# A change to a kernel

A Trainium2 kernel in Tile. Each change is traced through the code before it is run; then its result is given, and at the end why.

## The inputs

From the reference program:

~~~python
D_MODEL = 1024
BATCH = 1
SEQ = 1024
DEPTH = 1
D_RNN = D_MODEL
RG_HEADS = 4
RG_BLOCK = D_RNN // RG_HEADS
RG_C = 8.0
CONV4_WIDTH = 4
D_CONV = D_MODEL
CONV3_WIDTH = 3
D_FF = ((8 * D_MODEL + 3 * 256 - 1) // (3 * 256)) * 256
PLE_DIM = 256
EPS = 1e-6
IN_SPLITS = (D_RNN, D_RNN, D_CONV, D_CONV, D_CONV, D_MODEL, D_MODEL)
W_IN = sum(IN_SPLITS)
IN_OFFSETS = tuple(int(v) for v in np.cumsum(IN_SPLITS)[:-1])
kernel_name = "hybrid_rglru_shortconv_block"
_drawn_inputs = setup_inputs
def setup_inputs(seed: int = 0) -> dict:
    key = jax.random.key(seed)
    ks = jax.random.split(key, 20)
    def nrm(k, shape, fan_in):
        return jax.random.normal(k, shape, jnp.float32) * (fan_in ** -0.5)
    def gain(k, shape):
        return 1.0 + 0.05 * jax.random.normal(k, shape, jnp.float32)
    def bias(k, shape):
        return 0.02 * jax.random.normal(k, shape, jnp.float32)
    x = jax.random.normal(ks[0], (BATCH, SEQ, D_MODEL), jnp.float32)
    p = jax.random.normal(ks[1], (DEPTH, BATCH, SEQ, PLE_DIM), jnp.float32)
    g_mix = gain(ks[2], (DEPTH, D_MODEL))
    w_in = nrm(ks[3], (DEPTH, D_MODEL, W_IN), D_MODEL)
    conv4_w = nrm(ks[4], (DEPTH, CONV4_WIDTH, D_RNN), CONV4_WIDTH)
    conv4_b = bias(ks[5], (DEPTH, D_RNN))
    w_rg_r = nrm(ks[6], (DEPTH, RG_HEADS, RG_BLOCK, RG_BLOCK), RG_BLOCK)
    b_rg_r = bias(ks[7], (DEPTH, RG_HEADS, RG_BLOCK))
    w_rg_i = nrm(ks[8], (DEPTH, RG_HEADS, RG_BLOCK, RG_BLOCK), RG_BLOCK)
    b_rg_i = bias(ks[9], (DEPTH, RG_HEADS, RG_BLOCK))
    a_c = jax.random.uniform(ks[10], (DEPTH, D_RNN), jnp.float32, minval=0.9, maxval=0.999)
    a0 = a_c ** (1.0 / RG_C)
    lru_lambda = jnp.log(a0) - jnp.log1p(-a0)
    conv3_w = nrm(ks[11], (DEPTH, CONV3_WIDTH, D_CONV), CONV3_WIDTH)
    w_out = nrm(ks[12], (DEPTH, D_MODEL, D_MODEL), D_MODEL)
    g_ffn = gain(ks[13], (DEPTH, D_MODEL))
    w_gate_up = nrm(ks[14], (DEPTH, D_MODEL, 2 * D_FF), D_MODEL)
    w_down = nrm(ks[15], (DEPTH, D_FF, D_MODEL), D_FF)
    g_ple = gain(ks[16], (DEPTH, D_MODEL))
    w_ple_gate = nrm(ks[17], (DEPTH, D_MODEL, D_MODEL), D_MODEL)
    w_ple = nrm(ks[18], (DEPTH, PLE_DIM, D_MODEL), PLE_DIM)
    g_final = gain(ks[19], (D_MODEL,))
    return {"x": x, "p": p, "g_mix": g_mix, "w_in": w_in, "conv4_w": conv4_w,
            "conv4_b": conv4_b, "w_rg_r": w_rg_r, "b_rg_r": b_rg_r, "w_rg_i": w_rg_i,
            "b_rg_i": b_rg_i, "lru_lambda": lru_lambda, "conv3_w": conv3_w, "w_out": w_out,
            "g_ffn": g_ffn, "w_gate_up": w_gate_up, "w_down": w_down, "g_ple": g_ple,
            "w_ple_gate": w_ple_gate, "w_ple": w_ple, "g_final": g_final}
def setup_inputs(seed=0):
    import zlib
    import numpy as np
    out = dict(_drawn_inputs(seed))
    spreads = {}
    factors = {'b_rg_r': 62.554, 'b_rg_i': 38.711, 'g_ple': 7.587}
    for name, (base, spread) in spreads.items():
        noise = np.random.default_rng([zlib.crc32(name.encode()), seed]).standard_normal(out[name].shape)
        drawn = base * np.exp(spread * noise) if base else spread * noise
        out[name] = __import__('jax').numpy.asarray(drawn.astype(out[name].dtype))
    for name, factor in factors.items():
        out[name] = (out[name] * factor).astype(out[name].dtype)
    return out
~~~

## The kernel

This version passes the check below.

~~~python
from contextlib import ExitStack, nullcontext
import numpy as np
import concourse.bass as bass
import concourse.tile as tile
from concourse import mybir
from concourse.masks import make_identity
from concourse._compat import with_exitstack
F32 = mybir.dt.float32
F32R = mybir.dt.float32r
BF16 = mybir.dt.bfloat16
AF = mybir.ActivationFunctionType
ALU = mybir.AluOpType
P = 128
T = 1024
D = 1024
H = 512
DFF = 2816
NF = DFF // P
EPS = 1e-6
LEAD = 4
C_W4, C_B4, C_BR, C_BI, C_LAM, C_W3, C_GM, C_GF, C_GP, NCST = 0, 32, 40, 48, 56, 64, 88, 96, 104, 112
RX, RY, CB, CC, CX, GR, GC = range(7)
SECTION_ORDER = (RX, CC, CX, CB, GC, GR, RY)
PAIRS = [(h, s) for h in range(4) for s in SECTION_ORDER]
@with_exitstack
def kernel_body(ctx, tc, x, pT, w_in, w_gu, w_rg, w_out, w_down, w_pg, w_ple, cst, g_fin, out):
    nc = tc.nc
    def pool(st, name, bufs):
        return st.enter_context(tc.tile_pool(name=name, bufs=bufs, reuse_waits="tile"))
    cp = ctx.enter_context(tc.tile_pool(name="cp", bufs=1))
    ops = ctx.enter_context(tc.tile_pool(name="ops", bufs=7))
    sm = ctx.enter_context(tc.tile_pool(name="sm", bufs=2))
    ctx.enter_context(tc.tile_pool(name="line", bufs=1)).tile([P, 80], F32, name="line")
    pp = ctx.enter_context(tc.tile_pool(name="pp", bufs=8, space=bass.MemoryType.PSUM))
    m_d = tc.dram_tile([D, T], F32, name="m_d")
    act_d = tc.dram_tile([DFF, T], F32, name="act_d")
    x2_d = tc.dram_tile([T, D], F32, name="x2_d")
    x3_d = tc.dram_tile([T, D], F32, name="x3_d")
    pe_d = tc.dram_tile([T, D], F32, name="pe_d")
    def bank(name):
        return pp.tile([P, H], F32, tag="ps", name=name)
    def sooner(n):
        return tc.high_priority(offset=n) if n else nullcontext()
    ident = cp.tile([P, P], F32, name="ident")
    make_identity(nc, ident)
    cs = cp.tile([P, NCST], F32, name="cs")
    negc = cp.tile([P, 8], F32, name="negc")
    posc = cp.tile([P, 8], F32, name="posc")
    def col(c):
        return cs[:, c:c + 1]
    def split(hi, lo, src):
        nc.scalar.copy(hi, src)
        nc.vector.tensor_sub(lo, src, hi.bitcast(F32))
    def op_of(pieces, name):
        t = ops.tile([P, 2, 4, H], F32R, tag="op", name=name)
        k = 0
        for q in pieces:
            n = q.shape[1]
            split(t[:, 0, k:k + n], t[:, 1, k:k + n], q)
            k += n
        return t
    def each(fn, out, a, b):
        for o, i, j in zip(out, a, b):
            fn(o, i, j)
        return out
    add, sub = nc.vector.tensor_add, nc.vector.tensor_sub
    def halves(t, nk=4):
        return [t[:, 0:2], t[:, 2:nk]]
    def mm(ps, lhs, rhs, first, last, start):
        for n, (i, j) in enumerate(((1, 0), (0, 1), (0, 0))):
            nc.tensor.matmul(ps, lhs(i), rhs(j), start=start and first and n == 0,
                             stop=last and n == 2, skip_group_check=not start)
    def squares(ss, n, piece, jp):
        junk = jp.tile([P, D], BF16, tag="junk", name="junk", bufs=1)
        nc.scalar.activation(junk[:, :piece.shape[1]], piece, AF.Square, accum_out=ss[:, n:n + 1])
    root = [None]
    def rstd(ss, nb):
        v = sm.tile([P, nb], F32, name="rv")
        total = ss[:, 0:nb]
        for n in range(nb, ss.shape[1], nb):
            add(v, total, ss[:, n:n + nb])
            total = v
        nc.vector.tensor_scalar(out=v, in0=total, scalar1=1.0 / D, scalar2=EPS, op0=ALU.mult, op1=ALU.add)
        s = sm.tile([P, nb], F32, name="rs")
        root[0] = nc.scalar.sqrt(s, v)
        y = sm.tile([P, nb], F32, name="ry")
        nc.vector.reciprocal(y, s)
        t = sm.tile([P, nb], F32, name="rt")
        nc.vector.tensor_mul(t, y, y)
        nc.vector.scalar_tensor_tensor(out=t, in0=t, scalar=-0.5, in1=v, op0=ALU.mult, op1=ALU.mult)
        z = sm.tile([P, nb], F32, name="rz")
        nc.vector.scalar_tensor_tensor(out=z, in0=t, scalar=1.5, in1=y, op0=ALU.add, op1=ALU.mult)
        return z
    def scale_rows(xt, y, spread):
        for b in range(4):
            if spread:
                nc.vector.tensor_scalar_mul(xt[b], xt[b], y[:, b:b + 1])
            else:
                nc.scalar.activation(xt[b], xt[b], AF.Copy, scale=y[:, b:b + 1])
    def transposed(xt, kk):
        ps = bank("tp")
        for b in range(4):
            nc.tensor.transpose(ps[:, b * P:(b + 1) * P], xt[b][:, kk * P:(kk + 1) * P], ident)
        return ps
    def norm_half(xt, ss, gc, piece, spread):
        scale_rows(xt, rstd(ss, 4), spread)
        quarters = []
        for kh in range(2):
            q = [piece(), piece()]
            for k in range(4):
                kk = 4 * kh + k
                ps = transposed(xt, kk)
                dst = q[k // 2][:, k % 2]
                if spread and k % 2:
                    nc.vector.tensor_scalar_mul(dst, ps, col(gc + kk))
                else:
                    nc.scalar.activation(dst, ps, AF.Copy, scale=col(gc + kk))
            quarters.append(q)
        return quarters
    def right_operands(r11, r21, xt, ss, gc, piece, held=0):
        o = [op_of(r11, "b11"), op_of(r21, "b21")]
        banks = [bank("X") for _ in range(held)]
        for t in banks:
            nc.vector.memset(t[:, 0:1], 0.0)
        scale_rows(xt, rstd(ss, 4), True)
        second = []
        for kh in range(2):
            q = [piece(), piece()]
            for k in range(4):
                kk = 4 * kh + k
                ps = transposed(xt, kk)
                t = r11[k // 2][:, k % 2]
                nc.vector.scalar_tensor_tensor(out=t, in0=ps, scalar=col(gc + kk), in1=t,
                                               op0=ALU.mult, op1=ALU.subtract)
                nc.scalar.activation(q[k // 2][:, k % 2], ps, AF.Copy, scale=col(gc + kk))
            second.append(q)
            o.append(op_of(r11, "t%d" % (kh + 1)))
        r12, r22 = second
        with tc.high_priority(offset=-160):
            t3 = op_of(each(sub, r12, r22, r12), "t3")
            o.append(op_of(r22, "b22"))
            o.append(t3)
            o.append(op_of(each(sub, r21, r21, r11), "t4"))
        return o, banks
    def stream_pools(st):
        return {n: pool(st, n, bufs) for n, bufs in (("w1", 4), ("w2", 4), ("ws", 2), ("wp", 5), ("ev", 4), ("e0", LEAD), ("wq", 2))}
    def stream(pools, srcs, hops, banks, take, pump=lambda: None, ahead=2, early=0):
        n_pairs = len(srcs)
        order = (1, 2, 6, 5, 7, 3, 4)
        lead = min(LEAD, n_pairs)
        seq = [(q, i) for q in range(lead) for i in (1, 2)]
        slots = []
        for q in range(n_pairs):
            base = 5 * q if q < lead else 5 * (lead - 1) + 7 * (q - lead + 1)
            slots += [(base + 2 * n, q, i) for n, i in enumerate(order) if n > 1 or q >= lead]
        seq += [(q, i) for _, q, i in sorted(slots)]
        parts, dma = {}, [None]
        def part(q, i, j):
            if (q, i, j) not in parts:
                t = pools["w%d" % i].tile([P, 4, P], F32, tag="w", name="part")
                dma[0] = nc.sync.dma_start(out=t, in_=srcs[q][i - 1][:, 4 * (j - 1):4 * j])
                parts[q, i, j] = t
            return parts[q, i, j]
        def source(q, i):
            if i < 3:
                s = part(q, 1, i)
                if q < lead:
                    del parts[q, 1, i]
                return (s,)
            if i == 6:
                a11, a12, a21, a22 = (part(q, *ij) for ij in ((1, 1), (1, 2), (2, 1), (2, 2)))
                s1 = parts[q, 0, 0] = pools["ws"].tile([P, 4, P], F32, tag="ws", name="s1")
                add(s1, a21, a22)
                sub(a21, a11, a21)
                sub(a11, s1, a11)
                sub(a12, a12, a11)
            return (parts.pop((q, *{6: (1, 1), 5: (0, 0), 7: (2, 1), 3: (1, 2), 4: (2, 2)}[i])),)
        def high(s, k):
            t = pools["wq" if k >= 2 * lead and k % 7 > 4 else "wp"].tile([P, 2, 4, P], F32R, tag="wop", name="wop")
            nc.scalar.copy(t[:, 0], s)
            return t, s
        def low(t, s):
            sub(t[:, 1], s, t[:, 0].bitcast(F32))
            return t
        ready = [list(seq), [], [], []]
        def advance(n):
            for j, (fn, by) in reversed(list(enumerate(((source, 2), (high, 1), (low, 0))))):
                k = n + ahead + by
                if 0 <= k < len(seq):
                    with sooner(200 if k < 2 * lead else 0):
                        ready[j + 1].append(fn(*ready[j][k], *((k,) if j == 1 else ())))
        def keep(ps, name):
            t = pools["ev"].tile([P, H], F32, tag="ev", name=name)
            with tc.high_priority(offset=200):
                nc.scalar.copy(t, ps)
            return t
        right = dict(zip((1, 2, 5, 6, 3, 7, 4), hops))
        for n in range(-ahead - 2, 0):
            advance(n)
        X, Y, s1, p5, u2 = {}, {}, {}, {}, {}
        for n, (q, i) in enumerate(seq):
            advance(n)
            w = ready[3][n]
            if i == 1:
                ps = X[q] = banks.pop(0) if banks else bank("X")
            elif i == 2:
                ps = bank("Z")
            elif i == 5:
                ps = Y[q] = bank("Y")
            else:
                ps = (Y if i == 3 else X)[q]
            r = right[i]
            with sooner(150 if n < early else 0):
                for k in range(4):
                    mm(ps, lambda s: w[:, s, k, :], lambda s: r[:, s, k, :], k == 0, k == 3, i in (1, 2, 5))
            if i == 1:
                s1[q] = keep(ps, "s1")
            elif i == 2:
                take(q)(0, 0, ps, s1.pop(q))
            elif i == 5:
                p5[q] = keep(ps, "p5")
            elif i == 6:
                u2[q] = keep(ps, "u2")
            elif i == 3:
                take(q)(0, 1, ps, u2.pop(q))
            elif i == 7:
                take(q)(1, 1, ps, p5.pop(q))
            else:
                take(q)(1, 0, ps, None)
            pump()
        return dma[0].ins
    def deferred(work=()):
        due, count = [], [0]
        def later(n, fn):
            if n:
                due.append((count[0] + n, fn))
            else:
                fn()
        def pump():
            count[0] += 1
            now = [fn for n, fn in due if n <= count[0]]
            due[:] = [(n, fn) for n, fn in due if n > count[0]]
            for fn in now:
                fn()
            if work and next(work[0], False) is False:
                work.pop(0)
        def flush():
            while due or work:
                pump()
        return later, pump, flush
    def outer(a, b, s1, nk, acc, after=lambda i: None, mid=lambda: None):
        def prep(i):
            if i == 1:
                return op_of(a[0, 0], "a11"), op_of(b[0, 0], "b11")
            if i == 2:
                return op_of(a[0, 1], "a12"), op_of(b[1, 0], "b21")
            if i == 5:
                each(add, s1, a[1, 0], a[1, 1])
                each(sub, b[0, 0], b[0, 1], b[0, 0])
                return op_of(s1, "s1"), op_of(b[0, 0], "t1")
            if i == 6:
                each(sub, a[1, 0], a[0, 0], a[1, 0])
                each(sub, a[0, 0], s1, a[0, 0])
                each(sub, b[0, 0], b[1, 1], b[0, 0])
                return op_of(a[0, 0], "s2"), op_of(b[0, 0], "t2")
            if i == 3:
                each(sub, a[0, 1], a[0, 1], a[0, 0])
                return op_of(a[0, 1], "s4"), op_of(b[1, 1], "b22")
            if i == 7:
                each(sub, b[0, 1], b[1, 1], b[0, 1])
                return op_of(a[1, 0], "s3"), op_of(b[0, 1], "t3")
            each(sub, b[1, 0], b[1, 0], b[0, 0])
            return op_of(a[1, 1], "a22"), op_of(b[1, 0], "t4")
        order = (1, 2, 5, 6, 3, 7, 4)
        gives = {1: (0, 0), 2: (0, 0), 5: (1, 1), 6: (0, 1), 3: (0, 1), 7: (1, 1), 4: (1, 0)}
        queue = [prep(1), prep(2)]
        X = [bank("X") for _ in range(4)]
        Y = None
        for n, i in enumerate(order):
            ao, bo = queue.pop(0)
            if 0 < n < 5:
                queue.append(prep(order[n + 2]))
            if i == 2:
                banks = [bank("Z") for _ in range(4)]
            elif i == 5:
                banks = Y = [bank("Y") for _ in range(4)]
            else:
                banks = Y if i == 3 else X
            for tb in range(4):
                for k in range(nk):
                    mm(banks[tb], lambda s: ao[:, s, k, tb * P:(tb + 1) * P], lambda s: bo[:, s, k, :],
                       k == 0, k == nk - 1, i in (1, 2, 5))
                with tc.high_priority(offset=250):
                    acc(gives[i][0] * 4 + tb, gives[i][1], banks[tb])
            after(i)
            if i == 1:
                mid()
                queue.append(prep(5))
    def load(pieces, src, r0, c0, eng=nc.sync):
        for q in pieces:
            n = q.shape[1]
            eng.dma_start(out=q, in_=src[r0:r0 + n * P, c0:c0 + H].rearrange("(k p) t -> p k t", p=P))
            r0 += n * P
    class Frame:
        def __init__(self, st, name, nq):
            self.pq = pool(st, name + "q", nq)
            self.pb = pool(st, name + "b", 4)
            self.pj = pool(st, name + "j", 1)
            self.pa = pool(st, name + "a", 4)
            self.pr = pool(st, name + "r", 4)
        def q(self, name, nk=4):
            return halves(self.pq.tile([P, 4, H], F32, tag="q", name=name), nk)
        def xs(self, name="xt"):
            return [(self.pa if b < 4 else self.pb).tile([P, D], F32, tag="x", name=name) for b in range(8)]
        def r(self):
            return self.pr.tile([P, 2, H], F32, tag="r", name="r")
        def r_late(self):
            return self.pa.tile([P, 2, H], F32, tag="x", name="r_late")
    def x_pieces():
        for half, dh in ((0, 0), (1, 1), (0, 1), (1, 0)):
            for b in range(4 * half, 4 * half + 4):
                yield b, dh
    def load_x(src, xt, part=None):
        for b, dh in x_pieces():
            nc.sync.dma_start(out=xt[b][:, dh * H:(dh + 1) * H], in_=src[b * P:(b + 1) * P, dh * H:(dh + 1) * H])
    def stats():
        return [sm.tile([P, 8], F32, name="ss") for _ in range(2)]
    def residual(xt, ss, fr, last, store):
        def acc(b, dh, ps):
            piece = xt[b][:, dh * H:(dh + 1) * H]
            add(piece, ps, piece)
        def after(i):
            if not last:
                return
            half, dh = {3: (0, 1), 7: (1, 1), 4: (1, 0)}.get(i, (None, None))
            if half is None:
                return
            if i == 3:
                for b in range(4):
                    squares(ss[0], b, xt[b][:, 0:H], fr.pj)
                    nc.sync.dma_start(out=store[b * P:(b + 1) * P, 0:H], in_=xt[b][:, 0:H])
            for b in range(4 * half, 4 * half + 4):
                piece = xt[b][:, dh * H:(dh + 1) * H]
                squares(ss[half], 4 * dh + b % 4, piece, fr.pj)
                nc.sync.dma_start(out=store[b * P:(b + 1) * P, dh * H:(dh + 1) * H], in_=piece)
        return acc, after
    with ExitStack() as st:
        fr = Frame(st, "p0", 5)
        warm = sm.tile([P, 1], F32, name="warm", bufs=1)
        nc.vector.memset(warm, 1.0)
        nc.scalar.sqrt(warm, warm)
        prow, wple = fr.q("prow"), fr.q("wple")
        pl, wl = (ops.tile([P, 2, 4, H], F32R, tag="op", name=n) for n in ("o_p", "o_wple"))
        for h in range(2):
            for k in range(2):
                for t, o, src in ((prow, pl, pT), (wple, wl, w_ple)):
                    nc.sync.dma_start(out=t[h][:, k], in_=src[k * P:(k + 1) * P, h * H:(h + 1) * H])
                    split(o[:, 0, 2 * h + k], o[:, 1, 2 * h + k], t[h][:, k])
        xt = fr.xs()
        for b in range(8):
            nc.sync.dma_start(out=xt[b], in_=x[b * P:(b + 1) * P, :])
            if b == 0:
                nc.sync.dma_start(out=cs, in_=cst)
        ss = stats()
        def ple(dh, tbs=range(8)):
            for tb in tbs:
                ps = bank("ple")
                c = (tb % 4) * P
                for k in range(2):
                    mm(ps, lambda s: pl[:, s, 2 * (tb // 4) + k, c:c + P], lambda s: wl[:, s, 2 * dh + k, :],
                       k == 0, k == 1, True)
                t = fr.pj.tile([P, H], F32, tag="peo", name="peo", bufs=2)
                (nc.vector.tensor_copy if dh == 0 and tb < 4 else nc.scalar.copy)(t, ps)
                nc.sync.dma_start(out=pe_d[tb * P:(tb + 1) * P, dh * H:(dh + 1) * H], in_=t)
        ple(0)
        ple(1, range(4))
        for b in range(4):
            squares(ss[0], b, xt[b], fr.pj)
        r11, r21 = norm_half(xt[0:4], ss[0][:, 0:4], C_GM, fr.r, True)
        ple(1, range(4, 8))
        for b in range(4):
            squares(ss[1], b, xt[4 + b], fr.pj)
        hops, banks = right_operands(r11, r21, xt[4:8], ss[1][:, 0:4], C_GM, fr.r_late)
    with ExitStack() as st:
        sp = stream_pools(st)
        wp = sp["wp"]
        zp = pool(st, "zp", 7)
        tp = pool(st, "tp", 6)
        store = {}
        def ztile(name, early=False):
            return (sp["e0"].tile([P, 544], F32, tag="z", name=name)[:, 0:H + 4] if early
                    else zp.tile([P, H + 4], F32, tag="z", name=name))
        def ttile(name):
            return tp.tile([P, H], F32, tag="t", name=name)
        def gathered(dst, psum, sb):
            with tc.high_priority(offset=200):
                if sb is None:
                    nc.scalar.copy(dst, psum)
                else:
                    add(dst, psum, sb)
        def halo(sec, h, blk, width):
            a, b = store[sec, h, blk, 0], store[sec, h, blk, 1]
            nc.vector.memset(a[:, 4 - width:4], 0.0)
            nc.vector.tensor_copy(b[:, 4 - width:4], a[:, H + 4 - width:H + 4])
        def both(sec, h, blk):
            return (sec, h, blk, 0) in store and (sec, h, blk, 1) in store
        def recurrence(h):
            prev = [None, None]
            for half in range(2):
                xc, xo, rw, raw, gates, a = [], [], [], [], {}, []
                for blk in range(2):
                    c = 2 * h + blk
                    t = ttile("xc")
                    nc.scalar.activation(t, store[RX, h, blk, half][:, 4:H + 4], AF.Identity,
                                         scale=col(C_W4 + 24 + c), bias=col(C_B4 + c))
                    xc.append(t)
                for g in range(2):
                    t = sp["w2"].tile([P, 2, 256], F32, tag="w", name="rg_raw")
                    nc.sync.dma_start(out=t, in_=w_rg[h][:, g])
                    raw.append(t)
                def gate_high(g):
                    t = wp.tile([P, 2, 2, 256], F32R, tag="wop", name="rg_w")
                    nc.scalar.copy(t[:, 0], raw[g])
                    rw.append(t)
                def gate_low(g):
                    sub(rw[g][:, 1], raw[g], rw[g][:, 0].bitcast(F32))
                def gate_mm(g):
                    for blk in range(2):
                        ps = gates[blk, g] = bank("rg")
                        for it in range(2):
                            mm(ps, lambda s: rw[g][:, s, it, blk * P:(blk + 1) * P], lambda s: xo[it][:, s],
                               it == 0, it == 1, True)
                def gate_out(g):
                    for blk in range(2):
                        t = ttile("gate")
                        nc.scalar.activation(t, gates[blk, g], AF.Sigmoid, bias=col((C_BR, C_BI)[g] + 2 * h + blk))
                        gates[blk, g] = t
                yield
                for blk in range(2):
                    c = 2 * h + blk
                    xr, t = store.pop((RX, h, blk, half)), xc[blk]
                    for k in (2, 1, 0):
                        nc.vector.scalar_tensor_tensor(out=t, in0=xr[:, k + 1:k + 1 + H], scalar=col(C_W4 + 8 * k + c),
                                                       in1=t, op0=ALU.mult, op1=ALU.add)
                gate_high(0)
                yield
                for blk in range(2):
                    t = wp.tile([P, 2, H], F32R, tag="wop", name="xo")
                    nc.scalar.copy(t[:, 0], xc[blk])
                    xo.append(t)
                gate_low(0)
                yield
                for blk in range(2):
                    sub(xo[blk][:, 1], xc[blk], xo[blk][:, 0].bitcast(F32))
                gate_high(1)
                yield
                gate_mm(0)
                gate_low(1)
                yield
                gate_out(0)
                gate_mm(1)
                yield
                gate_out(1)
                for blk in range(2):
                    c = 2 * h + blk
                    r = gates[blk, 0]
                    t = ttile("a")
                    nc.scalar.activation(t, r, AF.Exp, scale=negc[:, c:c + 1])
                    nc.scalar.activation(r, r, AF.Tanh, scale=posc[:, c:c + 1])
                    a.append(t)
                yield
                squared = [bank("m2"), bank("m2")]
                for blk in range(2):
                    nc.vector.tensor_mul(xc[blk], xc[blk], gates[blk, 1])
                    nc.scalar.activation(squared[blk], a[blk], AF.Square)
                yield
                for blk in range(2):
                    r = gates[blk, 0]
                    nc.vector.scalar_tensor_tensor(out=r, in0=squared[blk], scalar=1.0, in1=r,
                                                   op0=ALU.add, op1=ALU.mult)
                yield
                for blk in range(2):
                    nc.scalar.sqrt(gates[blk, 0], gates[blk, 0])
                yield
                for blk in range(2):
                    nc.vector.tensor_mul(xc[blk], xc[blk], gates[blk, 0])
                    hs = ztile("hs", True)[:, 0:H]
                    nc.vector.tensor_tensor_scan(out=hs, data0=a[blk], data1=xc[blk],
                                                 initial=0.0 if half == 0 else prev[blk][:, H - 1:H],
                                                 op0=ALU.mult, op1=ALU.add)
                    prev[blk] = hs
                    store["h", h, blk, half] = hs
                yield
        def softplus():
            lam = cs[:, C_LAM:C_LAM + 8]
            def tiny(name):
                return sm.tile([P, 8], F32, name=name, bufs=1)
            neg, e, s, q, w = tiny("neg"), tiny("e"), tiny("s"), tiny("q"), tiny("w")
            nc.vector.tensor_scalar_mul(neg, lam, -1.0)
            nc.vector.tensor_tensor(out=w, in0=neg, in1=lam, op=ALU.max)
            with tc.issue_after(root[0].ins):
                nc.scalar.activation(e, w, AF.Exp, scale=-1.0)
            nc.vector.tensor_scalar_add(q, e, 2.0)
            nc.vector.reciprocal(q, q)
            nc.vector.tensor_mul(s, e, q)
            nc.vector.tensor_mul(q, s, s)
            nc.vector.memset(w, 1.0 / 19)
            for n in (17, 15, 13, 11, 9, 7, 5, 3, 1):
                nc.vector.tensor_mul(w, w, q)
                nc.vector.tensor_scalar_add(w, w, 1.0 / n)
            nc.vector.tensor_mul(w, w, s)
            nc.vector.tensor_scalar_mul(w, w, 2.0)
            nc.vector.tensor_scalar_max(neg, neg, 0.0)
            nc.vector.tensor_add(w, w, neg)
            nc.vector.tensor_scalar_mul(posc, w, 8.0)
            nc.vector.tensor_scalar_mul(negc, w, -8.0)
        work = []
        later, pump, flush = deferred(work)
        def need(key):
            while key not in store:
                next(work[0])
            return store[key]
        def gate_v(h, blk, half):
            key = h, blk, half
            if ("v", *key) not in store:
                return
            v = store["v", *key]
            for sec in (CB, GC):
                if (sec, *key) in store:
                    nc.vector.tensor_mul(v, v, store.pop((sec, *key)))
        def taker(h, sec):
            def take(blk, half, psum, sb):
                key = (h, blk, half)
                if sec in (RX, CC):
                    t = store[sec, *key] = ztile("z", h == 0 and blk == half == 0)
                    gathered(t[:, 4:H + 4], psum, sb)
                    if sec == RX and both(RX, h, blk):
                        halo(RX, h, blk, 3)
                        if both(RX, h, 1 - blk):
                            if h == 0:
                                softplus()
                            work.append(recurrence(h))
                    return
                t = ztile("z", h == 0 and sec in SECTION_ORDER[:LEAD])[:, 0:H]
                fn = {RY: AF.Gelu_apprx_tanh, GR: AF.Sigmoid, GC: AF.Sigmoid}.get(sec)
                if fn is not None and sb is None:
                    nc.scalar.activation(t, psum, fn)
                else:
                    gathered(t, psum, sb)
                    if fn is not None:
                        later(1, lambda: nc.scalar.activation(t, t, fn))
                later(2 if fn is not None else 1, lambda: use(t, *key))
            def use(t, *key):
                h, blk, half = key
                if sec == CX:
                    c = store.pop((CC, *key))
                    nc.vector.tensor_mul(c[:, 4:H + 4], c[:, 4:H + 4], t)
                    store[CX, *key] = c
                    if both(CX, h, blk):
                        halo(CX, h, blk, 2)
                        later(1, lambda: conv3(h, blk, 0))
                        later(2, lambda: conv3(h, blk, 1))
                elif sec in (CB, GC):
                    store[sec, *key] = t
                    gate_v(*key)
                elif sec == GR:
                    hs = need(("h", *key))
                    store["g", *key] = t
                    nc.vector.tensor_mul(t, t, hs)
                else:
                    v = store.pop(("v", *key))
                    nc.vector.tensor_mul(t, t, store.pop(("g", *key)))
                    add(v, v, t)
                    r0 = (2 * h + blk) * P
                    nc.sync.dma_start(out=m_d[r0:r0 + P, half * H:(half + 1) * H], in_=v)
            return take
        def conv3(h, blk, half):
            c = 2 * h + blk
            s = store.pop((CX, h, blk, half))
            v = ztile("v")[:, 0:H]
            nc.scalar.activation(v, s[:, 4:H + 4], AF.Copy, scale=col(C_W3 + 16 + c))
            def rest():
                for k in (1, 0):
                    nc.vector.scalar_tensor_tensor(out=v, in0=s[:, k + 2:k + 2 + H], scalar=col(C_W3 + 8 * k + c),
                                                   in1=v, op0=ALU.mult, op1=ALU.add)
                store["v", h, blk, half] = v
                gate_v(h, blk, half)
            later(1, rest)
        loaded = stream(sp, [w_in[s * 4 + h] for h, s in PAIRS], hops, banks, lambda n: taker(*PAIRS[n]), pump=pump, early=1)
        flush()
    def raw_pair(name):
        t = ops.tile([P, 2, 4, H], F32, tag="op", name=name)
        return t
    with ExitStack() as st:
        fr = Frame(st, "p2", 5)
        r1 = raw_pair("a11b11")
        a = {(0, 0): halves(r1[:, 0])}
        b = {(0, 0): halves(r1[:, 1])}
        with tc.issue_after(loaded):
            load(a[0, 0], m_d, 0, 0)
            load(b[0, 0], w_out, 0, 0)
        a[0, 1], b[1, 0] = fr.q("a12"), fr.q("b21")
        load(a[0, 1], m_d, H, 0)
        load(b[1, 0], w_out, H, 0, nc.gpsimd)
        xt = fr.xs()
        bc = raw_pair("bc")
        b[0, 1], b[1, 1] = halves(bc[:, 0]), halves(bc[:, 1])
        with tc.issue_after(loaded):
            load(b[0, 1], w_out, 0, H)
        a[1, 0], a[1, 1] = fr.q("a21"), fr.q("a22")
        load(a[1, 0], m_d, 0, H)
        load(a[1, 1], m_d, H, H)
        load_x(x, xt)
        load(b[1, 1], w_out, H, H)
        ss = stats()
        acc, after = residual(xt, ss, fr, True, x2_d)
        q_r = []
        def after2(i):
            after(i)
            if i == 3:
                q_r.extend(norm_half(xt[0:4], ss[0], C_GF, fr.r, False))
        outer(a, b, fr.q("s1"), 4, acc, after2)
        hops, banks = right_operands(*q_r, xt[4:8], ss[1], C_GF, fr.r_late, held=3)
    with ExitStack() as st:
        sp = stream_pools(st)
        ap = pool(st, "ap", 6)
        count = [0]
        held = {}
        later, pump, flush = deferred()
        def swiglu(f):
            def take(blk, half, psum, sb):
                t = psum
                if sb is not None:
                    count[0] += 1
                    t = (sp["e0"] if count[0] % 10 <= LEAD else ap).tile([P, H], F32, tag="a", name="a")
                    with tc.high_priority(offset=200):
                        add(t, psum, sb)
                if blk == 0:
                    nc.scalar.activation(t, t, AF.Silu)
                held[f, blk, half] = t
                if (f, 1 - blk, half) in held:
                    later(1 if sb is not None else 0, lambda: product(half))
            def product(half):
                r, u = held.pop((f, 0, half)), held.pop((f, 1, half))
                nc.vector.tensor_mul(r, u, r)
                nc.sync.dma_start(out=act_d[f * P:(f + 1) * P, half * H:(half + 1) * H], in_=r)
            return take
        loaded = stream(sp, [w_gu[f] for f in range(NF)], hops, banks, swiglu, pump)
        flush()
    with ExitStack() as st:
        fr = Frame(st, "p4", 5)
        chunks = ((0, 3), (6, 4), (14, 4))
        r1 = raw_pair("a11b11")
        qs = [fr.q(n) for n in ("a12", "b21", "a21", "a22", "s1")]
        bc = raw_pair("bc")
        xt = fr.xs()
        ss = stats()
        q_r = []
        for n, (f0, nk) in enumerate(chunks):
            k = [[q[0], q[1][:, 0:nk - 2]] for q in qs]
            a = {(0, 0): halves(r1[:, 0], nk), (0, 1): k[0], (1, 0): k[2], (1, 1): k[3]}
            b = {(0, 0): halves(r1[:, 1], nk), (1, 0): k[1], (0, 1): halves(bc[:, 0], nk), (1, 1): halves(bc[:, 1], nk)}
            r0, rh = f0 * P, nk * P
            with tc.issue_after(loaded):
                load(a[0, 0], act_d, r0, 0)
                load(b[0, 0], w_down, r0, 0)
            load(a[0, 1], act_d, r0 + rh, 0)
            load(b[1, 0], w_down, r0 + rh, 0, nc.gpsimd)
            with tc.issue_after(loaded):
                load(b[0, 1], w_down, r0, H)
            load(a[1, 0], act_d, r0, H, nc.gpsimd)
            load(a[1, 1], act_d, r0 + rh, H)
            if n == 0:
                load_x(x2_d, xt)
            load(b[1, 1], w_down, r0 + rh, H)
            acc, after = residual(xt, ss, fr, n == 2, x3_d)
            def after4(i):
                after(i)
                if n == 2 and i == 3:
                    q_r.extend(norm_half(xt[0:4], ss[0], C_GP, fr.r, False))
            outer(a, b, k[4], nk, acc, after4)
        raws = {(j, dh): fr.q("b") for dh in range(2) for j in range(2)}
        right = {}
        for dh in range(2):
            for j in range(2):
                load(raws[j, dh], w_pg, j * H, dh * H)
        def op_b(dh):
            for j in range(2):
                right[j, dh] = op_of(raws[j, dh], "b")
        def op_in_x(pieces, name):
            t = [[fr.pa.tile([P, 2, H], F32R, tag="x", name=name) for _ in range(2)] for _ in range(2)]
            for n, q in enumerate(pieces):
                split(t[0][n], t[1][n], q)
            return lambda s, k: t[s][k // 2][:, k % 2]
        def op_a(quarters):
            o = [op_of(quarters[0], "a")]
            return [lambda s, k: o[0][:, s, k], op_in_x(quarters[1], "a")]
        gf = fr.pj.tile([P, D], F32, tag="gf", name="gf")
        nc.sync.dma_start(out=gf, in_=g_fin)
        fin, fss = {}, {}
        def gate(b, dh, left, cuts=1, last=False):
            if b not in fin:
                t = fin[b] = fr.pq.tile([P, 2, D], F32, tag="q", name="fin")
                nc.sync.dma_start(out=t[:, 0], in_=x3_d[b * P:(b + 1) * P, :])
                nc.sync.dma_start(out=t[:, 1], in_=pe_d[b * P:(b + 1) * P, :])
                fss[b] = sm.tile([P, 3], F32, name="fss", bufs=4)
            c = (b % 4) * P
            width = H // cuts
            for cut in range(cuts):
                ps = bank("pg")[:, 0:width]
                r = slice(cut * width, (cut + 1) * width)
                for n, (i, j) in enumerate(((1, 0), (0, 1), (0, 0))):
                    for k in range(8):
                        nc.tensor.matmul(ps, left[k // 4](i, k % 4)[:, c:c + P], right[k // 4, dh][:, j, k % 4, r],
                                         start=n + k == 0, stop=n == 2 and k == 7)
                cols = slice(dh * H + cut * width, dh * H + (cut + 1) * width)
                xr, pr = fin[b][:, 0, cols], fin[b][:, 1, cols]
                t = nc.scalar.activation(ps, ps, AF.Sigmoid)
                if last and cut == cuts - 1:
                    with tc.issue_after(t.ins):
                        nc.scalar.sqrt(warm, warm)
                nc.vector.tensor_mul(pr, ps, pr)
                add(xr, xr, pr)
                squares(fss[b], dh + cut, xr, fr.pj)
                nc.vector.tensor_mul(xr, xr, gf[:, cols])
            if dh == 0:
                return
            y = rstd(fss[b][:, 0:1 + cuts], 1)
            for h in range(2):
                xr = fin[b][:, 0, h * H:(h + 1) * H]
                if h:
                    nc.scalar.activation(xr, xr, AF.Copy, scale=y)
                else:
                    nc.vector.tensor_scalar_mul(xr, xr, y)
                if last:
                    nc.sync.dma_start(out=out[b * P:(b + 1) * P, h * H:(h + 1) * H], in_=xr)
            if not last:
                nc.sync.dma_start(out=out[b * P:(b + 1) * P, :], in_=fin[b][:, 0])
        left0 = op_a(q_r)
        op_b(0)
        for b in range(2):
            gate(b, 0, left0)
        op_b(1)
        late = [p for n in ("r12", "r22") for p in fr.q(n)]
        q_late = norm_half(xt[4:8], ss[1], C_GP, lambda: late.pop(0), True)
        for b in range(2, 4):
            gate(b, 0, left0)
        left1 = [op_of(q_late[0], "a"), op_of(q_late[1], "a")]
        left1 = [lambda s, k, o=o: o[:, s, k] for o in left1]
        for b in range(4):
            gate(b, 1, left0)
        for b in range(4, 8):
            for dh in range(2):
                gate(b, dh, left1, 1 + (b == 7 and dh), b == 7 and dh)
def _columns(a):
    a = np.asarray(a).reshape(-1, 8, P)
    return a.transpose(2, 0, 1).reshape(P, -1)
def _pair_rows(w):
    n = w.shape[1]
    return np.ascontiguousarray(w.reshape(8, P, n, 2, P).transpose(2, 3, 1, 0, 4))
def _arrays(x, p, g_mix, w_in, conv4_w, conv4_b, w_rg_r, b_rg_r, w_rg_i, b_rg_i, lru_lambda, conv3_w, w_out,
            g_ffn, w_gate_up, w_down, g_ple, w_ple_gate, w_ple, g_final):
    c = np.ascontiguousarray
    n = lambda a: np.asarray(a)
    gu = n(w_gate_up)[0].reshape(D, 2, NF, P).transpose(0, 2, 1, 3)
    rg = np.stack([n(w_rg_r)[0], n(w_rg_i)[0]])
    return {
        "x": c(n(x)[0]),
        "pT": c(n(p)[0, 0].T),
        "w_in": _pair_rows(n(w_in)[0].reshape(D, 28, 2, P)),
        "w_gu": _pair_rows(gu),
        "w_rg": c(rg.reshape(2, 4, 2, P, 256).transpose(1, 3, 0, 2, 4)),
        "w_out": c(n(w_out)[0]),
        "w_down": c(n(w_down)[0]),
        "w_pg": c(n(w_ple_gate)[0]),
        "w_ple": c(n(w_ple)[0]),
        "cst": c(np.concatenate([_columns(n(a)[0]) for a in (conv4_w, conv4_b, b_rg_r, b_rg_i, lru_lambda, conv3_w,
                                                              g_mix, g_ffn, g_ple)], axis=1)),
        "g_fin": c(np.broadcast_to(n(g_final), (P, D))),
    }
def build(nc, arrays):
    args = [nc.dram_tensor(f"in_{k}", a.shape, mybir.dt.from_np(a.dtype), kind="ExternalInput").ap()
            for k, a in arrays.items()]
    out = nc.dram_tensor("out_0", (T, D), F32, kind="ExternalOutput").ap()
    with tile.TileContext(nc) as tc:
        kernel_body(tc, *args, out)
def kernel(**inputs):
    import concourse.bacc as bacc
    from concourse.bass_utils import run_bass_kernel_spmd as run
    arrays = _arrays(**inputs)
    nc = bacc.Bacc("TRN2", target_bir_lowering=False, num_devices=1, dynamic_dma_scratch_size=8192)
    build(nc, arrays)
    r = run(nc, [{f"in_{k}": a for k, a in arrays.items()}], core_ids=[0])
    return r.results[0]["out_0"].reshape(1, T, D)
~~~

## The check

Each version is built for the chip and then run in the instruction-level simulator with its race detector on. The run must end, and the outputs must be finite and agree with the reference within bounds. A version can fail by a data race, a semaphore race, a deadlock, NaN or inf, wrong values, a read of memory that it has not written, or a refusal by the build. The simulator fills memory that was never written with NaN and refuses most reads of bytes that still belong to an earlier tile. Tile gives a tile its slot at its first write; tiles of one tag take their slots in the order in which the code first writes them, while other ready work may be reordered; a deadlock over slots is found when the kernel is built. The race detector takes semaphore waits and drains, with what follows from them, as order. Queue order serves between TensorE's matmuls and transposes, except in the row-tile case below; on another engine it does not order a compute instruction's write after an earlier compute instruction's read, whatever the distance. It also counts as data races, when nothing orders them, two engines on one PSUM bank and 32-partition quadrant, reads included; two matmuls from different row tiles of one tiling mode into one bank and quadrant; and two Pool instructions in which different Q7 cores both read or both write the same 16 partitions, the cores being counted from each operand's start partition. A wait on an engine's compute instruction covers its earlier compute instructions. Most reads of SBUF or PSUM bytes last written under another tensor's name are refused, padding included.

## Change 1, to the kernel above

~~~diff
--- before.py
+++ after.py
@@ -67,9 +67,14 @@
     def halves(t, nk=4):
         return [t[:, 0:2], t[:, 2:nk]]
     def mm(ps, lhs, rhs, first, last, start):
-        for n, (i, j) in enumerate(((1, 0), (0, 1), (0, 0))):
-            nc.tensor.matmul(ps, lhs(i), rhs(j), start=start and first and n == 0,
-                             stop=last and n == 2, skip_group_check=not start)
+        return [nc.tensor.matmul(ps, lhs(i), rhs(j), start=start and first and n == 0,
+                                 stop=last and n == 2, skip_group_check=not start)
+                for n, (i, j) in enumerate(((1, 0), (0, 1), (0, 0)))]
+    def in_turn(groups):
+        for a, b in zip(groups, groups[1:]):
+            tc.add_manual_dep(b[0].ins, a[-1].ins.name,
+                              mybir.DependencyInfo(mybir.DependencyClass.NoSync, mybir.DependencyReason.DATA),
+                              reason="order of TensorE")
     def squares(ss, n, piece, jp):
         junk = jp.tile([P, D], BF16, tag="junk", name="junk", bufs=1)
         nc.scalar.activation(junk[:, :piece.shape[1]], piece, AF.Square, accum_out=ss[:, n:n + 1])
@@ -97,10 +102,11 @@
                 nc.vector.tensor_scalar_mul(xt[b], xt[b], y[:, b:b + 1])
             else:
                 nc.scalar.activation(xt[b], xt[b], AF.Copy, scale=y[:, b:b + 1])
+    turned = []
     def transposed(xt, kk):
         ps = bank("tp")
-        for b in range(4):
-            nc.tensor.transpose(ps[:, b * P:(b + 1) * P], xt[b][:, kk * P:(kk + 1) * P], ident)
+        turned.append([nc.tensor.transpose(ps[:, b * P:(b + 1) * P], xt[b][:, kk * P:(kk + 1) * P], ident)
+                       for b in range(4)])
         return ps
     def norm_half(xt, ss, gc, piece, spread):
         scale_rows(xt, rstd(ss, 4), spread)
@@ -144,7 +150,7 @@
         return o, banks
     def stream_pools(st):
         return {n: pool(st, n, bufs) for n, bufs in (("w1", 4), ("w2", 4), ("ws", 2), ("wp", 5), ("ev", 4), ("e0", LEAD), ("wq", 2))}
-    def stream(pools, srcs, hops, banks, take, pump=lambda: None, ahead=2, early=0):
+    def stream(pools, srcs, hops, banks, take, pump=lambda: None, ahead=2, made=None, turns=None):
         n_pairs = len(srcs)
         order = (1, 2, 6, 5, 7, 3, 4)
         lead = min(LEAD, n_pairs)
@@ -210,9 +216,15 @@
             else:
                 ps = (Y if i == 3 else X)[q]
             r = right[i]
-            with sooner(150 if n < early else 0):
+            front = made is not None and n < 2 * lead
+            with sooner(150 if front else 0):
+                g = []
                 for k in range(4):
-                    mm(ps, lambda s: w[:, s, k, :], lambda s: r[:, s, k, :], k == 0, k == 3, i in (1, 2, 5))
+                    g += mm(ps, lambda s: w[:, s, k, :], lambda s: r[:, s, k, :], k == 0, k == 3, i in (1, 2, 5))
+            if front:
+                made.append(g)
+                if n == 2 * lead - 1:
+                    in_turn(turns(made))
             if i == 1:
                 s1[q] = keep(ps, "s1")
             elif i == 2:
@@ -357,22 +369,29 @@
                     nc.sync.dma_start(out=t[h][:, k], in_=src[k * P:(k + 1) * P, h * H:(h + 1) * H])
                     split(o[:, 0, 2 * h + k], o[:, 1, 2 * h + k], t[h][:, k])
         xt = fr.xs()
+        xt = xt[4:] + xt[:4]
         for b in range(8):
             nc.sync.dma_start(out=xt[b], in_=x[b * P:(b + 1) * P, :])
             if b == 0:
                 nc.sync.dma_start(out=cs, in_=cst)
         ss = stats()
-        def ple(dh, tbs=range(8)):
-            for tb in tbs:
-                ps = bank("ple")
+        plg = []
+        def ple(dh, tbs, wide=False):
+            banks = {tb: bank("ple") for tb in tbs} if wide else {}
+            steps = [(tb, k) for k in range(2) for tb in tbs] if wide else [(tb, k) for tb in tbs for k in range(2)]
+            for tb, k in steps:
+                ps = banks[tb] if wide else banks.setdefault(tb, bank("ple")) if k == 0 else banks[tb]
                 c = (tb % 4) * P
-                for k in range(2):
-                    mm(ps, lambda s: pl[:, s, 2 * (tb // 4) + k, c:c + P], lambda s: wl[:, s, 2 * dh + k, :],
+                g = mm(ps, lambda s: pl[:, s, 2 * (tb // 4) + k, c:c + P], lambda s: wl[:, s, 2 * dh + k, :],
                        k == 0, k == 1, True)
+                plg.append(g)
+                if k == 0:
+                    continue
                 t = fr.pj.tile([P, H], F32, tag="peo", name="peo", bufs=2)
                 (nc.vector.tensor_copy if dh == 0 and tb < 4 else nc.scalar.copy)(t, ps)
                 nc.sync.dma_start(out=pe_d[tb * P:(tb + 1) * P, dh * H:(dh + 1) * H], in_=t)
-        ple(0)
+        ple(0, range(4), True)
+        ple(0, range(4, 8))
         ple(1, range(4))
         for b in range(4):
             squares(ss[0], b, xt[b], fr.pj)
@@ -380,7 +399,13 @@
         ple(1, range(4, 8))
         for b in range(4):
             squares(ss[1], b, xt[4 + b], fr.pj)
-        hops, banks = right_operands(r11, r21, xt[4:8], ss[1][:, 0:4], C_GM, fr.r_late)
+        spare = []
+        def r_late():
+            if not spare:
+                t = ops.tile([P, 2, 4, H], F32, tag="op", name="r_late")
+                spare.extend(halves(t[:, 1]) + halves(t[:, 0]))
+            return spare.pop()
+        hops, banks = right_operands(r11, r21, xt[4:8], ss[1][:, 0:4], C_GM, r_late)
     with ExitStack() as st:
         sp = stream_pools(st)
         wp = sp["wp"]
@@ -586,7 +611,10 @@
                 store["v", h, blk, half] = v
                 gate_v(h, blk, half)
             later(1, rest)
-        loaded = stream(sp, [w_in[s * 4 + h] for h, s in PAIRS], hops, banks, lambda n: taker(*PAIRS[n]), pump=pump, early=1)
+        def turns(made):
+            t, e = list(turned[:16]), list(plg)
+            return (e[:22] + t[:4] + e[22:24])
+        loaded = stream(sp, [w_in[s * 4 + h] for h, s in PAIRS], hops, banks, lambda n: taker(*PAIRS[n]), pump=pump, made=[], turns=turns)
         flush()
     def raw_pair(name):
         t = ops.tile([P, 2, 4, H], F32, tag="op", name=name)
~~~

### Trace

1. The diff, hunk by hunk.
 - `mm` returns its three matmuls as a list. New `in_turn(groups)` puts a NoSync edge between the first instruction of each group and the last of the group before.
 - `turned` collects the four transposes of each `transposed` call. PSUM tag "ps" is touched, with no new tile.
 - `stream` loses `early` and gains `made` and `turns`.
 - In the stream loop, `front` raises priority for n < 8 when `made` is given. At n == 7 it calls `in_turn(turns(made))`.
 - `xt = xt[4:] + xt[:4]` swaps pools `pa` and `pb` for the x rows.
 - `ple` gets `wide`, the list `plg`, and a k-outer order for the first four banks.
 - `r_late` now takes one "op" tile of `ops` instead of four "x" tiles of `pa`.
 - `turns` returns `e[:22] + t[:4] + e[22:24]`, and the first `stream` call passes it.

2. `mm` return value. The comprehension runs n = 0, 1, 2 at once, calling `lhs(i)` and `rhs(j)` immediately, with the same flags as before. Callers that ignore the list, such as `outer` and `gate_mm`, are unaffected. In `stream`, `g += mm(...)` over four k gives 12 matmuls. In `ple`, `g` holds 3. This closes.

3. `wide` in `ple`. `ple(0, range(4), True)` makes four tiles, then steps (0,0),(1,0),(2,0),(3,0),(0,1),...,(3,1). Is an accumulation broken by four open groups? Each is in its own "ps" tile, and each tile is one 2 KiB bank. The start flag of tb 1 clears only its own bank's bits, as the Trainium skill's PSUM page gives the zero region. Evacuation happens only after k == 1, because of `if k == 0: continue`. In the narrow form, `banks.setdefault(tb, bank("ple"))` is evaluated only at k == 0, so one tile per tb is made, and k == 1 reads `banks[tb]`. Two "peo" slots serve as before. This closes.

4. Bytes read by `wide`. Step (0,0) reads `pl[:, s, 0]` and `wl[:, s, 0]`; step (0,1) reads index 1. The splits for h = 0, k = 0 and 1 write both before. This closes.

5. The x swap. `xt[0:4]` now lie in `pb` and `xt[4:8]` in `pa`, each with four buffers and eight tiles in all. `norm_half` reads `xt[0:4]` and `right_operands` reads `xt[4:8]`, with the row index b following the list. The only former competitor for `pa`, the old `fr.r_late`, is not called in this frame. This closes.

6. `r_late` in `ops`. First writes of tag "op" are: o_p, o_wple, b11, b21, r_late, t1, t2, making seven of seven slots. Then come t3, b22 and t4. Can these three find slots? o_p and o_wple free once all `ple` matmuls are done, giving t3 and b22 their slots. t4 needs a third slot. r_late's last readers are the t3 subtraction and split and the b22 split, and all precede t4's first write in code and do not depend on t4. So r_late frees for t4, and the seven held are exactly the hops.
 Pieces: `spare` is halves of `t[:, 1]`, then of `t[:, 0]`. Four pops give the two halves of `t[:, 0]` (r12), then the two of `t[:, 1]` (r22). The pieces are disjoint and each is fully written by two k steps before being read. The tile has the same bytes per partition as an F32R one, 16 KiB, so there is no growth. This closes, provided the `ple` matmuls can finish, which step 8 examines.

7. Contents of the edge list. `plg` gets 8 groups from dh 0, tb 0..3; 8 from dh 0, tb 4..7 (e8..e15); 8 from dh 1, tb 0..3 (e16..e23); then 8 more from `ple(1, range(4, 8))`. So e22 is dh 1, tb 3, k = 0 and e23 is the same bank at k = 1. `turned[0..7]` come from the first `norm_half`, issued in code after `ple(1, range(4))`. The list is therefore e0..e21, t0, t1, t2, t3, e22, e23. Direction: the documented call records an edge from the first argument to the named instruction, and `issue_after` speaks of an edge "to `ins` from each instruction" that must come later. With `b[0].ins` and `a[-1].ins.name`, b follows a. Edges among e0..e21 agree with code order, as do those among t0..t3. The odd one is e22[0] after t3[-1], an edge from an instruction traced earlier to one traced later.

8. Does that edge agree with the slots of tag "ps"? Number its tiles by first write in code. dh 0 makes tiles 0..7. dh 1 makes tile 8 (e16), tile 9 (e18), tile 10 (e20) and tile 11 (e22). The transposes make tile 12 (t0), 13 (t1), 14 (t2) and 15 (t3). Tile 11 gets its slot at its first write, and that write is e22[0], since k == 0 comes first. Tiles of one tag are first written in code order, so t0[0] (tile 12) cannot be placed until e22[0] has been placed. The new edges demand t0[0] before t1[0], t1[0] before t2[0], t2[0] before t3[0], and e22[0] after t3[-1].
 The chain is: e22[0] waits for t3[-1], t3 waits through the edges for t0, and t0 waits for tile 11's first write, e22[0]. That is a cycle.

9. Could free banks dissolve it? Eight buffers exist, and tiles 0..7 are released as their copies to "peo" finish. Free slots therefore exist for tiles 8 to 15 eventually, but the cycle is over allocation order, not count. Could priority dissolve it? `sooner` and `high_priority` change only the choice among ready work, and neither end is ever ready. Could e23 be the first writer instead? It carries no start (k == 0 is false) and accumulates into the bank e22 starts; it also comes after e22 in the list. A cut at 23 would have put the first write ahead of the transposes, but the printed cut is at 22.

10. Remaining places. `front` covers n = 0..7, priority only. `made` reaches length 8, `turns` ignores its argument, and the call happens once. The second `stream` has `made` None, so it adds no edges. The edges are added before the TileContext exits, and scheduling happens at that exit, so they are in force. All edges join TensorE to TensorE, where queue order is enough. No new operand is illegal.

11. Weighing. Bank use, `r_late` slots, the x swap and flags all close. The edge from t3 to e22 against the first-write order of tag "ps" is a cycle on every schedule and is met while the build allocates slots, before anything runs. The forecast is a deadlock found at build. The remaining doubt is whether the allocator really refuses to let tile 12 be written before tile 11.

Verdict before the run: it deadlocks (chance of passing: 6 in 100).

### Result

The version deadlocked.

~~~text
DeadlockException: Deadlock detected!
Tile wop_594 (needed by I-595, InstTensorCopy from kernel.py::186) is waiting for a slot of tag 'wop' (without tag= or offset=, a tile's tag is its name) of pool 'wp' (bufs=5); all of that tag's slots are held by wop_539, wop_544, wop_549, wop_554, wop_574.
Tile part_638 (needed by I-639, InstDMACopy from kernel.py::167) is waiting for a slot of tag 'w' of pool 'w1' (bufs=4); all of that tag's slots are held by part_576, part_596, part_616, part_636.
Tile part_808 (needed by I-809, InstDMACopy from kernel.py::167) is waiting for a slot of tag 'w' of pool 'w2' (bufs=4); all of that tag's slots are held by part_640, part_642, part_708, part_710.
If the tiles on a line above must be live at the same time, raise bufs= for their tag or give some of them another tag.
  line 820, in kernel: build(nc, arrays)
  line 813, in build: with tile.TileContext(nc) as tc:
~~~

## Trying a fix

Step 8 found it. The `wop`, `w1` and `w2` lines, with `wop_594`, `part_638` and `part_808` waiting, are the stream's prefetch stalled behind it. The cut at 22 in `turns` must leave bank 11's first writer ahead of `t[:4]`; a cut at 23 supplies that and still interleaves.

~~~diff
--- before.py
+++ after.py
@@ -614,5 +614,5 @@
         def turns(made):
             t, e = list(turned[:16]), list(plg)
-            return (e[:22] + t[:4] + e[22:24])
+            return (e[:23] + t[:4] + e[23:24])
         loaded = stream(sp, [w_in[s * 4 + h] for h, s in PAIRS], hops, banks, lambda n: taker(*PAIRS[n]), pump=pump, made=[], turns=turns)
         flush()
~~~

With `e[:23]`, `e22` opens tile 11 before `t0` opens tile 12, so edges and first-write order agree. Tiles 8 to 11 and 12 to 15 fill the eight banks, and none of the four transposes needs the release of tile 11, which `e23` finishes after them. The open accumulation stays in its own bank. The later tiles `t3`, `b22` and `t4` of tag `op` could still hide a slot fault, but their count closes at seven. A pass is likely. Chance of passing: 88 in 100.

The patched version passed the check.

The pass confirms that moving `e[22]` ahead of `t[:4]` removes the deadlock; it does not single out the wide `ple`, the x swap or the new `r_late`, which were not tested alone, and the patched version was not run on a chip. The patch cures the fault for the check. It gives up one group of three matmuls after the transposes, so of the `ple` groups in the list only `e[23]` still follows them. Cutting at 24 would also mend the order but leave none of the listed groups there.

## Why change 1 failed

The rule that decides the case is Tile's: tiles of one tag are first written in the order in which the code writes them. An added edge that asks for the reverse closes a cycle over order, which no free bank dissolves. Before the change no added edge tied the matmuls of `ple` to the transposes, so the first writes of tag "ps" could keep code order.

On a chip. The build stops while the instructions are being ordered, so no program exists and nothing reaches a chip.

The trace in hindsight. Step 8 decided it, and step 9 rightly set aside free banks and priority. The deadlock, and the pass of the patched version, which differs only in the `turns` list, settle the doubt left in step 11, whether Tile really holds tile 12 behind tile 11. The pass is also consistent with steps 3 to 6, since the wide `ple`, the x swap and the new `r_late` stand unchanged in it. The trace did not foresee that the message would name the stalled weight tags instead of "ps". It named no second fault, and the runs showed none.

To carry over. When manual order edges are added between instructions that write tiles of one tag, number those tiles in code order and check that no edge, alone or together with other edges and waits, puts a later tile's first write before an earlier one's. A deadlock message may list only the pools that stall behind such a cycle.
